# A change to a kernel

A Trainium2 kernel in Tile. Each change is traced through the code before it is run; then its result is given, and at the end why.

## The inputs

From the reference program:

~~~python
D_MODEL = 1024
BATCH = 1
SEQ = 512
DEPTH = 1
MIX_WIDTH = D_MODEL
CONV_WIDTH = MIX_WIDTH // 2
FFT_WIDTH = MIX_WIDTH - CONV_WIDTH
GROUP_DIM = 64
CONV_HEADS = CONV_WIDTH // GROUP_DIM
FFT_GROUPS = FFT_WIDTH // GROUP_DIM
IN_PROJ_WIDTH = 3 * CONV_WIDTH + FFT_WIDTH
CONV_K = 3
MEM_LEN = 256
XATTN_HEADS = 4
XATTN_HEAD_DIM = D_MODEL // XATTN_HEADS
N_EXPERTS = 32
TOP_K = 4
D_EXPERT = D_MODEL
SWIGLU_LIMIT = 7.0
SWIGLU_ALPHA = 1.702
ROW_BLOCK = 128
EPS = 1e-5
CHUNK = 64
QBLK = 128
MIX_WIDTH_2 = D_MODEL
DIFF_QK_DIM = 64
DIFF_V_DIM = 2 * DIFF_QK_DIM
DIFF_HEADS = (MIX_WIDTH_2 // 2) // DIFF_V_DIM
SB_DIM = 64
SB_HEADS = (MIX_WIDTH_2 // 2) // SB_DIM
NUM_BUCKETS = 32
MAX_DISTANCE = 128
D_FF = ((8 * D_MODEL + 3 * 256 - 1) // (3 * 256)) * 256
EPS_2 = 1e-6
DIFF_Q_COLS = DIFF_HEADS * 2 * DIFF_QK_DIM
DIFF_V_COLS = DIFF_HEADS * DIFF_V_DIM
SB_COLS = SB_HEADS * SB_DIM
IN_COLS = 2 * DIFF_Q_COLS + DIFF_V_COLS + 3 * SB_COLS
_drawn_inputs = setup_inputs
def setup_inputs(seed=0):
    out = dict(first_inputs(seed))
    for name, value in second_inputs(seed + 1).items():
        if name != "x":
            out[name + "_2"] = value
    return out
def setup_inputs(seed=0):
    import zlib
    import numpy as np
    out = dict(_drawn_inputs(seed))
    spreads = {}
    factors = {'norm_xattn': 5.584,
     'norm_mem': 3.624,
     'b_gate_up': 5.017,
     'b_down': 4.83,
     'lambda_q1_2': 7.143,
     'lambda_k1_2': 6.05,
     'lambda_q2_2': 181.504,
     'diff_out_norm_w_2': 2.798,
     'norm_ffn': 3.097,
     'b_router': 4.413,
     'lambda_k2_2': 64.0,
     'sb_out_norm_w_2': 3.622,
     'norm2_w_2': 2.748}
    for name, (base, spread) in spreads.items():
        noise = np.random.default_rng([zlib.crc32(name.encode()), seed]).standard_normal(out[name].shape)
        drawn = base * np.exp(spread * noise) if base else spread * noise
        out[name] = __import__('jax').numpy.asarray(drawn.astype(out[name].dtype))
    for name, factor in factors.items():
        out[name] = (out[name] * factor).astype(out[name].dtype)
    return out
~~~

## The kernel

This version passes the check below. Parts that the changes do not touch are left out, as marked.

~~~python
import math
from contextlib import ExitStack
import numpy as np
import concourse.bass as bass
import concourse.tile as tile
from concourse import mybir
from concourse.masks import make_identity
from concourse._compat import with_exitstack
F32 = mybir.dt.float32
F32R = mybir.dt.float32r
F16 = mybir.dt.float16
BF = mybir.dt.bfloat16
# ... lines 13 to 42 left out
(C_MIX, C_CONV, C_FFT, C_XATT, C_MEM, C_TAPS, C_N1, C_N2, C_SB, C_DIFF, C_Q, C_K, C_FFN,
# ... lines 44 to 62 left out
def block_kernel(ctx: ExitStack, tc: tile.TileContext, a: dict, out: bass.AP, start="mix", stop="tail"):
# ... lines 64 to 67 left out
    rawp = ctx.enter_context(tc.tile_pool(name="rawp", bufs=RAW))
    hlp = ctx.enter_context(tc.tile_pool(name="hlp", bufs=2))
    dram = ctx.enter_context(tc.tile_pool(name="dram", bufs=1, space=bass.MemoryType.DRAM))
    psp = ctx.enter_context(tc.tile_pool(name="psp", bufs=8, space=bass.MemoryType.PSUM))
    def bank(dt=F32):
        return psp.tile([P, 512], dt, tag="b", name="b")
# ... lines 74 to 148 left out
            r = (pools[key] if key else rawp).tile(list(ap.shape), F32, tag="raw", name="raw")
# ... lines 150 to 214 left out
    before = const.tile([P, P], BF, name="before")
# ... lines 216 to 226 left out
    def column_constants(vrow):
# ... lines 228 to 234 left out
        for name, r in (("sb_out_norm_w_2", C_SB), ("q_norm_w_2", C_Q), ("k_norm_w_2", C_K)):
# ... lines 236 to 243 left out
    def col(c):
        return vcol[:, c:c + 1]
    def slot(shape, dt=F32R):
        return pools["slots"].tile(shape, dt, tag="s", name="s")
# ... lines 248 to 284 left out
    def proj_N(name, src, n, tick=None):
        h, l = chunk(name)
        for tt in range(n // 2):
# ... lines 288 to 293 left out
            yield ps
# ... lines 295 to 317 left out
    def tail_constants(tmp):
# ... lines 319 to 334 left out
        nc.vector.tensor_scalar(gq[:, 0:1], col(C_Q), 0.125, None, ALU.mult)
        nc.vector.tensor_scalar(gq[:, 1:2], col(C_DIFF), 1.0 - LAMBDA_INIT, None, ALU.mult)
# ... lines 337 to 347 left out
    def mixing():
        pre = ExitStack()
        pools["slots"] = pre.enter_context(tc.tile_pool(name="b8", bufs=13))
        sc = pre.enter_context(tc.tile_pool(name="sc", bufs=2))
        def wide2(nm, bufs=4):
# ... lines 353 to 376 left out
        for dt in range(ND):
            flip(mem, NM, dt, memT[dt], col(C_MEM + dt))
# ... lines 379 to 390 left out
        for c in range(4):
# ... lines 392 to 404 left out
            if c > 0:
                for dt in range(3 * c - 3, min(3 * c, ND)):
                    flip(x, NT, dt, hT[dt], col(C_MIX + dt))
# ... lines 408 to 449 left out
        def conv_half(c):
# ... lines 451 to 455 left out
            yield
            for j, ps in enumerate(proj_T(f"v{c}", hT)):
# ... lines 458 to 462 left out
                nc.vector.tensor_scalar(t, cv[:, 0:512], col(k), None, ALU.mult)
                nc.vector.scalar_tensor_tensor(t, cv[:, 1:513], col(k + 4), t, ALU.mult, ALU.add)
                nc.vector.scalar_tensor_tensor(t, cv[:, 2:514], col(k + 8), t, ALU.mult, ALU.add)
                nc.gpsimd.tensor_tensor(t, t, rb, ALU.mult)
            yield
            if not yT:
                yT.update(enumerate(hl8(4)))
            for j, ps in enumerate(proj_T(f"b{c}", hT)):
# ... lines 471 to 474 left out
                evac(t, yT[ct][0], yT[ct][1], col(C_CONV + ct))
        g0, g1 = conv_half(0), conv_half(1)
        u = u_half(0)
        next(g0)
        channel_dft(0, u)
        next(g0)
        next(g0, None)
        next(g1)
        next(g1)
        u = u_half(1)
        next(g1, None)
# ... lines 486 to 488 left out
        for q in range(2):
            h, l = chunk(f"dft{q}")
            s = slice(q * P, (q + 1) * P)
            for ct in range(4):
                mm3(yps[ct], [(*(t[:, i, ct % 2, s] for t in ab[ct // 2]), h[:, i, :], l[:, i, :])
                              for i in range(NT)], q == 0, q == 1)
                if q == 1:
                    square(yps[ct], "f")
                    evac(yps[ct], *yT[4 + ct], col(C_FFT + ct))
# ... lines 498 to 505 left out
        res = Residual(sc, "x", lambda dt: flip(x, NT, dt, hT[dt], col(C_XATT + dt)))
# ... lines 507 to 627 left out
    def router_visits(room):
        lg.append(bank())
        waiting = []
# ... lines 631 to 634 left out
        def visit(dt):
            t = room()
# ... lines 637 to 639 left out
            flip(x, NT, dt, (h, l), col(C_FFN + dt))
# ... lines 641 to 645 left out
    def moe():
        me = ExitStack()
        pools["raw"] = me.enter_context(tc.tile_pool(name="raw2", bufs=RAW2))
# ... lines 649 to 875 left out
                        r = ov.tile([P, n // 2, m], F32, tag="raw", name="raw")
# ... lines 877 to 897 left out
                t = pools["raw"].tile([P, 2, D], F32, tag="raw", name="yt")
# ... lines 899 to 922 left out
        def deliver(ys, e, turned, step):
            yh, yl = ys
            for s in range(2):
                c = slice(s * 512, s * 512 + 512)
                for i in range(NT):
                    ps = bank()
                    t = slice(i * P, (i + 1) * P)
                    nc.tensor.matmul(ps, turned[:, t], yh[:, c], start=True, stop=False)
                    nc.tensor.matmul(ps, turned[:, t], yl[:, c], start=False, stop=True)
# ... lines 932 to 934 left out
        def turn_marks(e):
# ... lines 936 to 939 left out
            t = m1.tile([P, S], F32R, tag="turned", name="turned")
# ... lines 941 to 944 left out
        for e in range(NE + 1):
# ... lines 946 to 951 left out
            if last is not None:
                a0, u1, f = last
                if f in LATE:
                    turned = turn_marks(f)
# ... lines 956 to 958 left out
                if f in LATE:
                    ys = rows_of(pd)
                else:
                    send(pd, idx[:, f, 1:2])
            if e < NE:
# ... lines 964 to 968 left out
                if last is not None and f in LATE:
                    deliver(ys, f, turned, nothing)
# ... lines 971 to 975 left out
        deliver(ys, f, turned, lambda: add_back(1) if coming else None)
# ... lines 977 to 980 left out
    def tail():
        te = ExitStack()
        pools["slots"] = te.enter_context(tc.tile_pool(name="t8", bufs=12))
        sc = te.enter_context(tc.tile_pool(name="ts", bufs=2))
# ... lines 985 to 1021 left out
        def tick():
            for g in side[:2]:
                try:
                    next(g)
# ... lines 1026 to 1064 left out
        def head_norm(y, sq, n, gain, k, room, eps=None):
            m = P // n
            ps = bank()
            for i in range(NT):
                nc.tensor.matmul(ps[:, m * i:m * i + m], sq[:, i * P:(i + 1) * P], halves if m == 2 else ones,
                                 start=True, stop=True)
            r = sc.tile([P, 8], F32, tag="hr", name="hr")
            if eps is None:
                rstd(ps[:, :m * NT], n, EPS_2, r[:, :m * NT])
            else:
                nc.vector.scalar_tensor_tensor(r[:, :NT], ps[:, :NT], 1.0 / n, eps, ALU.mult, ALU.add)
                power(r[:, :NT])
            t = r[:, 0:NT, None].to_broadcast([P, NT, P])
            if m == 2:
                t = sc.tile([P, NT, P], F32, tag="ysq", name="t", bufs=1)
                nc.vector.tensor_copy(t.rearrange("p i (m n) -> p (i m) n", m=m),
                                      r[:, :, None].to_broadcast([P, m * NT, n]))
            yield
            ps = bank()
            for i in range(NT):
                nc.tensor.transpose(ps[:, i * P:(i + 1) * P], t[:, i, :], ident)
            nc.vector.scalar_tensor_tensor(y, y, gain, ps, ALU.mult, ALU.mult)
            mixT[k] = room()
            evac(y, *mixT[k])
        def outs():
            t = []
            def room(j):
                if not t:
                    t.append(slot([P, 2, 2, S]))
                return t[0][:, 0, j, :], t[0][:, 1, j, :]
            return room
        def width(i):
            return P * (i + 1), max(256, P * (i + 1))
        def stick(u, late=None):
            pq, q = parts2(("sq", u), late)
            for j in range(2):
                evac(pq[j], q[:, 0, j, :], q[:, 1, j, :], 0.125)
            pk, k = parts2(("sk", u))
            if u == 0:
                rb.append(spread(rp_, NT, sc, "rbc"))
                nc.vector.tensor_scalar(rn, rp_, -1.0, None, ALU.mult)
            for j in range(2):
                t = sc.tile([P, S], F32, tag="om", name="t", bufs=3)
                nc.vector.tensor_tensor(t, pk[j], rb[0], ALU.mult)
                nc.scalar.activation(k[:, 0, j, :], t, AF.Copy)
                nc.vector.tensor_tensor(k[:, 1, j, :], t, k[:, 0, j, :].bitcast(F32), ALU.subtract)
            if u == 0:
                for i in range(NT):
                    nc.gpsimd.tensor_scalar(x[:, i, :], x[:, i, :], rr[:, 0, i:i + 1], None, ALU.mult)
            v = []
            def z(h):
                j, hh = divmod(h, 2)
                c = slice(64 * hh, 64 * hh + 64)
                at = []
                first = bank()
                for blocks in ((0, 1), (2,), (3,)):
                    pss = []
                    for i in blocks:
                        w, wp = width(i)
                        t = slice(i * P, (i + 1) * P)
                        ps = first[:, 256 * i:256 * i + 256] if i < 2 else bank()
                        mm3(ps[:, :wp], [(q[c, 0, j, t], q[c, 1, j, t], k[c, 0, j, :wp], k[c, 1, j, :wp])], True, False)
                        nc.tensor.matmul(ps[:, w - P:w], idb, neg, start=False, stop=True)
                        pss.append((i, w, ps))
                    for i, w, ps in pss:
                        b = sc.tile([P, w], F32, tag=f"at{i}", name="be")
                        o = sc.tile([P, w], F32, tag="om", name="om", bufs=3)
                        nc.scalar.activation(o, ps[:, :w], AF.Sigmoid, scale=rn[:, i:i + 1])
                        nc.scalar.activation(b, ps[:, :w], AF.Sigmoid, scale=rp_[:, i:i + 1])
                        nc.vector.tensor_tensor_scan(o[:, ::-1], o[:, ::-1], o[:, ::-1], 1.0, ALU.mult, ALU.bypass)
                        nc.vector.tensor_tensor(b[:, :w - 1], b[:, :w - 1], o[:, 1:w], ALU.mult)
                        at.append(b)
                return at
            def av(h, wts, y, sq):
                j, hh = divmod(h, 2)
                c = slice(64 * hh, 64 * hh + 64)
                py = weigh(wts, v[0], j * P)
                nc.scalar.activation(sq[c], py[c], AF.Square)
                nc.scalar.activation(y[c], py[c], AF.Copy)
            def heads():
                room = outs()
                at, w, ys, n = {}, {}, {}, {}
                def turned(h):
                    w[h] = turn_weights(at.pop(h))
                def weighed(h):
                    j = h // 2
                    if h % 2 == 0:
# ... lines 1152 to 1160 stand in the diff
                yield
                turned(0)
                at[2] = z(2)
# ... lines 1164 to 1169 stand in the diff
                at[3] = z(3)
                yield
# ... lines 1172 to 1177 stand in the diff
                yield
                turned(3)
# ... lines 1180 to 1185 stand in the diff
            v.append(values(("sv", u)))
        late_n = []
        def normed(name, gain, between=None):
            g = []
            for tt, ps in enumerate(proj_N(name, hT, NT, tick)):
                pg = ps.rearrange("p t (g d) -> p (t g) d", d=64)
                if late_n:
                    late_n.pop()()
                sq = sc.tile([P, 8, 64], F32, tag="om", name="gsq", bufs=3)
                nc.scalar.activation(sq, pg, AF.Square)
                r = sc.tile([P, 8], F32, tag="gr", name="gr")
                nc.vector.tensor_reduce(r, sq, AX, ALU.add)
                for q in range(2):
                    i = 2 * tt + q
                    nc.vector.tensor_scalar(r[:, 4 * q:4 * q + 4], r[:, 4 * q:4 * q + 4], 1.0 / 64,
                                            rr[:, 3, i:i + 1], ALU.mult, ALU.add)
                power(r)
                if between and tt == 1:
                    between()
                def scale(pg=pg, r=r):
                    n = sc.tile([P, 2, 256], F32, tag="gn", name="gn", bufs=3)
                    nc.vector.tensor_tensor(n.rearrange("p t (g d) -> p (t g) d", d=64), pg,
                                            r[:, :, None].to_broadcast([P, 8, 64]), ALU.mult)
                    g.append(n)
                late_n.append(scale)
            def turn():
                t = slot([P, 2, 2, S])
                for j in range(2):
                    ps = bank()
                    for i in range(NT):
                        nc.tensor.transpose(ps[:, i * P:(i + 1) * P], g[i // 2][:, i % 2, j * P:(j + 1) * P], ident)
                    evac(ps, t[:, 0, j, :], t[:, 1, j, :], gain)
                return t
            return turn
        def diff(u):
            qs = normed(("dq", u), gq[:, 0:1])
            qq = []
            k = normed(("dk", u), col(C_K), lambda: qq.append(qs()))
            q = qq[0]
            v = []
            def heads():
                bias = sc.tile([P, 2, 512], F32, tag="bias", name="bias", bufs=1)
                for h in range(2):
                    nc.gpsimd.dma_start(bias[:, h, :], bass.AP(tensor=btab.tensor,
                                                               offset=btab.offset + (2 * u + h) * 640,
                                                               ap=[[1, P], [1, 512]]))
                nc.gpsimd.memset(bias[0:64, :, 0:64], NEG)
                late_n.pop()()
                yield
                kk = k()
                yield
                room = outs()
                at, w, ys, n = {}, {}, {}, {}
                sums = sc.tile([P, 2, 2, NT], F32, tag="sums", name="sums")
                eps = sc.tile([P, 2, NT], F32, tag="eps", name="eps")
                late = []
                def weigh_second(j, i, e0, e1):
                    m = sc.tile([P, 1], F32, tag="dr", name="dr", bufs=4)
                    nc.vector.reciprocal(m, sums[:, j, 1, i:i + 1])
                    nc.vector.scalar_tensor_tensor(m, m, lam[:, 3:4], sums[:, j, 0, i:i + 1], ALU.mult, ALU.mult)
                    nc.vector.scalar_tensor_tensor(e0, e1, m, e0, ALU.mult, ALU.add)
                    if i == NT - 1:
                        nc.vector.scalar_tensor_tensor(eps[:, j, :], sums[:, j, 0, :], EPS_2, sums[:, j, 0, :],
                                                       ALU.mult, ALU.mult)
                def flush():
# ... lines 1251 to 1256 stand in the diff
                        w, wp = width(i)
                        t = slice(i * P, (i + 1) * P)
                        for c in range(2):
                            r = slice(64 * c, 64 * c + 64)
                            ps = both[c][:, 256 * i:256 * i + 256] if both else bank()
                            mm3(ps[:, :wp], [(q[r, 0, j, t], q[r, 1, j, t], kk[r, 0, j, :wp], kk[r, 1, j, :wp])])
                            pss[i, c] = ps
                    new = []
                    for i in blocks:
                        w, wp = width(i)
                        m = sc.tile([P, 2], F32, tag="dm", name="dm", bufs=4)
                        pr = []
                        for c in range(2):
                            e = sc.tile([P, w], F32, tag=f"at{i}", name="e") if c == 0 else \
                                sc.tile([P, w], F32, tag="om", name="e", bufs=3)
                            nc.vector.tensor_tensor_reduce(out=e, in0=pss[i, c][:, :w], in1=bias[:, j, 0:w][:, ::-1],
                                                           scale=1.0, scalar=-3.0e38, op0=ALU.add, op1=ALU.max,
                                                           accum_out=m[:, c:c + 1])
                            pr.append(e)
                        nc.vector.tensor_scalar(m, m, -1.0, None, ALU.mult)
                        for c in range(2):
                            nc.scalar.activation(pr[c], pr[c], AF.Exp, bias=m[:, c:c + 1],
# ... lines 1279 to 1285 stand in the diff
                def weighed(j):
                    py = weigh(w.pop(j), v[0], j * P)
                    y = sc.tile([P, S], F32, tag="y", name="y")
                    sq = sc.tile([P, S], F32, tag="ysq", name="ysq", bufs=1)
                    nc.scalar.activation(sq, py, AF.Square)
                    nc.scalar.activation(y, py, AF.Copy)
                    ys[j] = y, sq
                def normed_(j):
                    n[j] = head_norm(*ys[j], P, gq[:, 1:2], 2 * u + j, lambda: room(j), eps[:, j, :])
                    next(n[j])
                part(0, 0, 1)
                yield
                part(0, 2)
                yield
                part(0, 3)
                yield
                part(1, 0, 1)
                yield
                while not v:
                    yield
                turned(0)
                part(1, 2)
                yield
                weighed(0)
                part(1, 3)
                yield
                normed_(0)
                flush()
                yield
                turned(1)
                yield
                weighed(1)
                yield
                normed_(1)
                next(n[0], None)
                yield
                yield
                next(n[1], None)
            side.append(heads())
            v.append(values(("dv", u)))
        rb = []
        for kind, u in UNITS:
            if kind == "s":
                stick(u, norms if u == 0 else None)
            else:
                diff(u)
        h2T = []
        rsd = Residual(sc, "z", lambda dt: flip(x, NT, dt, h2T[dt], col(C_N2 + dt)))
        late_k = [6, 7]
        early = [k for k in range(ND) if k not in late_k]
        open_ = []
        def o2(w, ps, ks, i, first, last_):
            t = slice(i * P, (i + 1) * P)
            h, l = w
            mm3(ps[i // 2][:, i % 2, :], [(mixT[k][0][:, t], mixT[k][1][:, t], h[:, k, :], l[:, k, :]) for k in ks],
                first, last_)
        def grow(c, ps):
            s = slice(c * 256, (c + 1) * 256)
            for tt in range(2):
                t = slice(2 * tt, 2 * tt + 2)
                nc.vector.tensor_tensor(x[:, t, s], ps[tt], x[:, t, s], ALU.add)
                for i in (2 * tt, 2 * tt + 1):
                    rsd.grown(c, i)
        for c in range(2):
            w = chunk(("o2", c))
            state["held"] = plan[("o2", 0)]
            ps = [bank().rearrange("p (t c) -> p t c", t=2) for _ in range(2)]
            for i in range(NT):
                o2(w, ps, early, i, i % 2 == 0, False)
                tick()
            open_.append((w, ps))
        drain()
        for c, (w, ps) in enumerate(open_):
            for i in range(NT):
                o2(w, ps, late_k, i, False, i % 2 == 1)
            grow(c, ps)
        state["held"] = None
        h2T.extend(hl8(8))
        for c in range(2, 4):
            w = chunk(("o2", c))
# ... lines 1366 to 1461 left out
~~~

## The check

Each version is built for the chip and then run in the instruction-level simulator with its race detector on. The run must end, and the outputs must be finite and agree with the reference within bounds. A version can fail by a data race, a semaphore race, a deadlock, NaN or inf, wrong values, a read of memory that it has not written, or a refusal by the build. The simulator fills memory that was never written with NaN and refuses most reads of bytes that still belong to an earlier tile. Tile gives a tile its slot at its first write; tiles of one tag take their slots in the order in which the code first writes them, while other ready work may be reordered; a deadlock over slots is found when the kernel is built. The race detector takes semaphore waits and drains, with what follows from them, as order. Queue order serves between TensorE's matmuls and transposes, except in the row-tile case below; on another engine it does not order a compute instruction's write after an earlier compute instruction's read, whatever the distance. It also counts as data races, when nothing orders them, two engines on one PSUM bank and 32-partition quadrant, reads included; two matmuls from different row tiles of one tiling mode into one bank and quadrant; and two Pool instructions in which different Q7 cores both read or both write the same 16 partitions, the cores being counted from each operand's start partition. A wait on an engine's compute instruction covers its earlier compute instructions. Most reads of SBUF or PSUM bytes last written under another tensor's name are refused, padding included.

## Change 1, to the kernel above

~~~diff
--- before.py
+++ after.py
@@ -1152,9 +1152,9 @@
                         ys[j] = (sc.tile([P, S], F32, tag="y", name="y"),
                                  sc.tile([P, S], F32, tag="ysq", name="ysq", bufs=1))
                     av(h, w.pop(h), *ys[j])
-                    if h % 2 == 1:
-                        n[j] = head_norm(*ys[j], 64, col(C_SB), 4 + 2 * u + j, lambda: room(j))
-                        next(n[j])
+                def normed_(j):
+                    n[j] = head_norm(*ys[j], 64, col(C_SB), 4 + 2 * u + j, lambda: room(j))
+                    next(n[j])
                 at[0] = z(0)
                 yield
                 at[1] = z(1)
@@ -1164,6 +1164,7 @@
                 yield
                 while not v:
                     yield
+                yield
                 weighed(0)
                 yield
                 turned(1)
@@ -1172,6 +1173,7 @@
                 weighed(1)
                 yield
                 turned(2)
+                normed_(0)
                 yield
                 next(n[0], None)
                 weighed(2)
@@ -1180,6 +1182,7 @@
                 yield
                 weighed(3)
                 yield
+                normed_(1)
                 yield
                 next(n[1], None)
             side.append(heads())
@@ -1251,6 +1254,7 @@
                     while late:
                         weigh_second(*late.pop(0))
                 def part(j, *blocks):
+                    flush()
                     pss = {}
                     both = [bank(), bank()] if 0 in blocks else None
                     for i in blocks:
@@ -1279,7 +1283,6 @@
                                                  accum_out=sums[:, j, c, i:i + 1])
                         new.append((j, i, *pr))
                         at.setdefault(j, []).append(pr[0])
-                    flush()
                     late.extend(new)
                 def turned(j):
                     w[j] = turn_weights(at.pop(j))
~~~

### Trace

1. Hunks in order.
   - Hunk 1: in `stick`, `head_norm` leaves `weighed` and becomes `normed_(j)`. It touches tags `ysq` (bufs=1), `y`, `hr` (2 each) and `b` (8 banks).
   - Hunk 2: one more `yield` after `while not v`.
   - Hunk 3: `normed_(0)` after `turned(2)`.
   - Hunk 4: `normed_(1)` one yield after `weighed(3)`.
   - Hunks 5 and 6: in `part`, `flush()` moves from the end to the start. It touches tag `om` (3 slots), `dr`, `sums`, `eps`.

2. New names. `normed_(j)` uses `n`, `ys`, `room` and its own parameter `j`, so the lambda binds that `j`. `ys[0]` is filled at h=0 and its halves are written by `av` for h=0 and h=1, both before `normed_(0)`. `ys[1]` comes from h=2 and h=3, before `normed_(1)`. `next(n[0], None)` and `next(n[1], None)` each follow their `normed_` by one yield. No generator is missing and no half is unwritten.

3. New stick segments: T0 z0; T1 z1; T2 turned0, z2; T3 the v wait; T4 weighed0; T5 turned1, z3; T6 weighed1; T7 turned2, normed0; T8 next n0, weighed2; T9 turned3; T10 weighed3; T11 normed1; T12 next n1. Formerly weighed0 stood at T3, normed0 at T5, next n0 at T7 and the end at T11.

4. Can one stick unit block itself on the single `ysq` slot? sq0 is written at T4 and T6 and read by the ones/halves matmuls at T7. Then `t` (also `ysq`) takes the slot at T7 and is transposed at T8. `weighed(2)` follows that `next` in T8. The second round is T8/T10, T11, T12. Each tile's last read is written before the next tile's first write, so no cycle arises inside the unit.

5. Can the flush move break `om`? Each `part` puts one `om` tile per block in `late`. part(0,0,1) holds 2. Formerly part(0,2) wrote a third before flushing; now the 2 are released first. Trips: (0,2) flushes 2 and adds 1; (0,3) flushes 1 and adds 1; (1,0,1) flushes 1 and adds 2; (1,3) flushes 1 and adds 1, which D8's `flush()` clears. The peak falls from 3 to 2.

6. Is weight data complete when turned? `turned(0)` comes after part(1,0,1), whose opening flush handles (0,3) and writes `eps[:, 0, :]`. `turned(1)` comes after D8's flush. `normed_(1)` reads `eps` later still. `sums` is filled by the Exp `accum_out` before its entry joins `late`. Hunks 5 and 6 keep all values.

7. The remaining question is two generators at once, since `for g in side[:2]` advances two. Diff segments: D7 writes sq0, D8 reads it; D10 writes sq1, D11 reads it. With m=1 its `t` is not a `ysq` tile. A cycle would come from a diff sq write inside a stick hold (T4..T7) with the diff's own norm matmul coded before T7: its bank would precede the bank that frees the slot.

8. Offsets. `UNITS` and parts of `tick` and `values` are left out. `proj_N` with n=4 yields twice; if each of three projections ticked only twice, that would make about 6 ticks a unit. Stick ahead of diff by 6: D7 meets T13, after the stick's end. Diff ahead of stick by 6: D10 meets T4, with the older generator run first, so its sq is written first and read at D11=T5; the stick's sq merely waits. By 7: D10=T3 and D11=T4, fully before. By 5: D10=T5 and D11=T6, both before T7, which would be the cycle.

9. Is 5 likely? The stick is now one segment longer, so a third unit limited by `side[:2]` may start a tick later. `late_k = [6, 7]` belongs to stick u=1, which suggests that it comes last, waiting for an earlier diff to finish; its lag behind the preceding diff is then nearer 7 than 5. The added yield also moves its first `ysq` write a tick later. The lines that would fix this are not printed.

10. `y` and `hr`. At offset 7 the diff's y0 is consumed by `next(n[0])` at D11 before the stick's T4 write in that tick. The diff's two `hr` tiles end by D13, before T7. Stick `hr` is read at once by the `tensor_copy`. These close.

11. Weighing: no data fault appears, as Tile orders the moved reads. The riskiest access is the longer sq hold on `ysq` between T4 and T7 beside a diff unit; within the unit `normed_(0)` reads sq at T7 and `next(n[0], None)` before `weighed(2)` frees the slot from `t`, and the phase closes it between units on the likely schedule. A pass is forecast, with a slot deadlock as the alternative.

Verdict before the run: it passes the check (chance of passing: 66 in 100).

### Result

The version passed the check.

## Why change 1 passed

A near version deadlocked:

~~~text
DeadlockException: Deadlock detected!
Tile ysq_16067 (needed by I-16081, InstActivation from kernel.py::1142) is waiting for a slot of tag 'ysq' (without tag= or offset=, a tile's tag is its name) of pool 'ts' (bufs=1); all of that tag's slots are held by t_16046.
Tile raw_16261 (needed by I-16262, InstDMACopy from kernel.py::150) is waiting for a slot of tag 'raw' (without tag= or offset=, a tile's tag is its name) of pool 'rawp' (bufs=2); all of that tag's slots are held by raw_15813, raw_15992.
[cut]
~~~

From that version to this one:

~~~diff
--- before.py
+++ after.py
@@ -1176,8 +1176,8 @@
                 normed_(0)
                 yield
+                next(n[0], None)
                 weighed(2)
                 yield
                 turned(3)
-                next(n[0], None)
                 yield
                 weighed(3)
~~~

`ysq` in pool `ts` has one slot, and three kinds of tile share it: stick's `sq`, the diff heads' `ysq`, and head_norm's `t` for `m == 2`. The riskiest spot is `t`. `normed_(0)` writes it with `nc.vector.tensor_copy`, but its only readers, `nc.tensor.transpose(ps[:, i * P:(i + 1) * P], t[:, i, :], ident)`, stand after head_norm's `yield`, so only `next(n[0], None)` emits them. The next claim by the same unit is `weighed(2)`, whose first write is `nc.scalar.activation(sq[c], py[c], AF.Square)`.

Here `next(n[0], None)` comes directly before `weighed(2)`, so the readers that free the slot are written before the claim.

The near version put it after `turned(3)`. Its message names that order: `ysq_16067`, needed by `I-16081` (InstActivation), waits while `t_16046` holds the slot. The transposes that would release it came later in the code; the printed message does not show what kept them from being moved ahead. The `raw_16261` wait on `rawp` is likely a consequence, since raw loads feed work stalled behind it.

The rule comes from the message and the check's terms: with bufs=1, a tile's last reader should be written before the next tile's first write; a reader written later can run first only if nothing it needs waits behind that claim.

On a chip. No chip run of this version is shown, and a pass in the simulator leaves that open.

The trace in hindsight. The forecast was right. Step 4 decided it: `t` takes the slot at T7, its transposes come at T8, and `weighed(2)` follows that `next`. This is the pair the near version's message shows. Step 7 is too narrow: it names only the hold T4..T7, but `t` holds the slot from T7 to T8, the second `sq` from T8 to T11 and the second `t` from T11 to T12. Recounted: segments T0 to T12 with the `while not v` loop counted as no tick, D7 to D13 and the fall of the held `om` tiles from 3 to 2 all hold (the list `late` itself never exceeded 2); step 5 merely skips part(1,2).

Steps 8 and 9 rest on left-out lines (`UNITS`, part of `tick`, `values`): "about 6 ticks a unit" and "nearer 7 than 5" are guesses. The pass settles that the real phase makes no slot cycle between units, not what the phase is.

To carry over. When a generator-style helper is split from its caller and its tile sits in a one-slot tag, check that the `next` emitting the tile's last readers is written before the next first write under that tag.
